# A change to a kernel

A Trainium2 kernel in raw Bass. Each change is traced through the code before it is run; then its result is given, and at the end why.

## The inputs

From the reference program:

~~~python
D_MODEL = 1024
BATCH = 1
SEQ = 256
DEPTH = 2
N_HEADS = 16
HEAD_DIM = D_MODEL // N_HEADS
N_MIXERS = 2
GRID_W = 64
NA_ROWS = 8
NA_COLS = 16
DIL_GROUPS = ((128, 1), (512, 4), (2048, 16))
N_GROUPS = len(DIL_GROUPS)
BAND_BLOCK = 128
D_FF = -(-8 * D_MODEL // (3 * 256)) * 256
RMS_EPS = 1e-6
NEG_INF = -1e30
N_A_LAYERS = (DEPTH + 1) // 2
N_B_LAYERS = DEPTH // 2
DEPTH_2 = 1
CTX_LEN = 256
N_MOD = 6
ADA_SCALE = 0.5
LN_EPS = 1e-5
DN_ALPHA = (2 * DEPTH_2) ** 0.25
DN_BETA = (8 * DEPTH_2) ** -0.25
SSD_HEADS = 8
SSD_HEAD_DIM = 64
SSD_INNER = SSD_HEADS * SSD_HEAD_DIM
SSD_GROUPS = 2
SSD_STATE = 128
SSD_CONV = 3
SSD_CHUNK = 128
SSD_XBC = SSD_INNER + 2 * SSD_GROUPS * SSD_STATE
RWKV_HEADS = 4
RWKV_HEAD_DIM = 64
RWKV_WIDTH = RWKV_HEADS * RWKV_HEAD_DIM
RWKV_DECAY_LORA = 64
RWKV_ICLR_LORA = 64
RWKV_GATE_LORA = 128
RWKV_COLS = 3 * RWKV_WIDTH + 2 * RWKV_DECAY_LORA + 2 * RWKV_ICLR_LORA + RWKV_GATE_LORA
RWKV_LNX_EPS = 64e-5
GLA_HEADS = 4
GLA_KEY_DIM = 32
def setup_inputs(seed=0):
    out = dict(first_inputs(seed))
    for name, value in second_inputs(seed + 1).items():
        if name != "x":
            out[name + "_2"] = value
    return out
def setup_inputs(seed=0):
    import zlib
    import numpy as np
    out = dict(_drawn_inputs(seed))
    spreads = {}
    factors = {'ctx_2': 16.051,
     'c_ctx_2': 5.481,
     'ada_b_2': 2.754,
     'ssd_conv_b_2': 56.67,
     'ssd_dt_bias_2': 37.24,
     'ssd_a_log_2': 30.752,
     'ssd_d_2': 170.854,
     'ssd_norm_w_2': 45.488,
     'rwkv_mu_2': 3.347,
     'rwkv_w0_2': 11.426,
     'rwkv_w2_2': 58.982,
     'rwkv_a0_2': 8.0,
     'rwkv_a2_2': 7.732,
     'rwkv_kk_2': 200.0,
     'rwkv_ka_2': 6.956,
     'rwkv_rk_2': 5.953,
     'rwkv_lnx_w_2': 200.0,
     'rwkv_lnx_b_2': 200.0,
     'gla_gu_2': 17.46,
     'gla_gb_2': 24.003,
     'gla_norm_w_2': 200.0,
     'ln2_b_2': 2.804}
    for name, (base, spread) in spreads.items():
        noise = np.random.default_rng([zlib.crc32(name.encode()), seed]).standard_normal(out[name].shape)
        drawn = base * np.exp(spread * noise) if base else spread * noise
        out[name] = jnp.asarray(drawn.astype(out[name].dtype))
    for name, factor in factors.items():
        out[name] = (out[name] * factor).astype(out[name].dtype)
    return out
~~~

## The kernel

This version passes the check below. Parts that the changes do not touch are left out, as marked.

~~~python
from contextlib import ExitStack
import numpy as np
import concourse.bass as bass
from concourse import mybir
F32 = mybir.dt.float32
F32R = mybir.dt.float32r
I32 = mybir.dt.int32
ALU = mybir.AluOpType
ACT = mybir.ActivationFunctionType
X = mybir.AxisListType.X
P = 128
D = 1024
KC = D // P
SEQ = 256
# ... lines 15 to 18 left out
HEADS = 16
HD = 64
# ... lines 21 to 24 left out
GROUPS = 3
# ... lines 26 to 44 left out
DIL_W = 384
# ... lines 46 to 57 left out
def weave_order(steps, j_rw, jobs):
# ... lines 59 to 93 left out
    order += tail + [("ssd_pre", 3)] + [("turn", t) for t in range(4)]
# ... lines 95 to 97 left out
SECOND_USE = {
# ... lines 99 to 104 left out
    "spare_n": ("dil_pT", 32), "spare_end": ("dil_pv", 16), "spare_of": ("dil_o", 16), "spares": ("dil_max", 48),
# ... lines 106 to 110 left out
def constants():
# ... lines 112 to 171 left out
    nd = np.zeros((P, NT, DIL_W), np.float32)
# ... lines 173 to 188 left out
def program(nc, d, out, names):
    ctx = ExitStack()
    sems = {}
    def S(name):
        name = SECOND_USE.get(name, (name, 0))[0]
        if name not in sems:
            sems[name] = ctx.enter_context(nc.semaphore(name))
        return sems[name]
    def at(name, n):
        return S(name), SECOND_USE.get(name, (name, 0))[1] + n
# ... lines 199 to 204 left out
    def alloc(*shape, dt=F32):
        n = int(np.prod(shape))
        a = mem[:, top[0]:top[0] + n]
        top[0] += -(-n // 8) * 8
        high[0] = max(high[0], top[0])
        assert top[0] <= MEM, (top[0], shape)
        if dt is not F32:
            a = a.bitcast(dt)
        names_ = "abcd"[:len(shape)]
        if len(shape) > 1:
            a = a.rearrange(f"p ({' '.join(names_)}) -> p {' '.join(names_)}",
                            **{k: v for k, v in zip(names_[1:], shape[1:])})
        return a
# ... lines 218 to 222 left out
    def bank(b, n=512, off=0):
        return psum[:, b, off:off + n]
# ... lines 225 to 228 left out
    cst = alloc(sum(n for _, n in names.values()))
# ... lines 230 to 258 left out
    oT = xn.rearrange("p t c -> p (t c)").rearrange("p (c s) -> p c s", c=KC)
# ... lines 260 to 265 left out
    def split_product(pe, out, lhs, rhs, start, stop, **kw):
        for k, (a, b) in enumerate(((0, 0), (0, 1), (1, 0))):
# ... lines 268 to 297 left out
    def hi_act(act, n, i=None):
# ... lines 299 to 303 left out
        act.activation(w_hi[n % HI][:, 0, :], ring[:, n % SLOTS, :], ACT.Copy).then_inc(S("w_hi"), 1)
# ... lines 305 to 389 left out
    def by_residue(a):
        return a.rearrange("p (i r) -> p r i", r=4)
    def residues(a):
        return a.rearrange("p (r i) -> p r i", r=4)
    def rms_hi_act(act, gain, first, turned=False):
        k = norm_n["act"]
        norm_n["act"] += 1
        for q in range(4):
            act.wait_ge(S("norm_turned"), 4 * k + q + 1)
            for c in (2 * q, 2 * q + 1):
                o, i = x_hi[:, c, :], turned_bank(first, c)
                if turned:
                    o, i = residues(o), by_residue(i)
                act.activation(o, i, ACT.Copy, scale=gain[:, c:c + 1]).then_inc(S("norm_T"), 1)
# ... lines 404 to 410 left out
    def rms_lo_dve(dve, gain, first, turned=False):
        k = norm_n["dve"]
        norm_n["dve"] += 1
        for c in range(KC):
            dve.wait_ge(S("norm_T"), KC * k + c + 1)
            o, i, hi = x_lo[:, c, :], turned_bank(first, c), x_hi_f[:, c, :]
            if turned:
                o, i, hi = residues(o), by_residue(i), residues(hi)
# ... lines 419 to 477 left out
    def experts_sp(sp, n, up, down):
# ... lines 479 to 485 left out
        with sp.Fori(1, (n - 1) // 2) as i:
            for j in range(2):
                srcs = list(up(2 * i + 1 + j)) + [down(2 * i + j)]
                for m, w in enumerate(srcs):
# ... lines 490 to 531 left out
        down(1, 7, None, 1, False, False)
        with pe.Fori(1, (n - 1) // 2) as i:
            for j in range(2):
                up(2 * i + (1 + j), 2 + 3 * j, i, False)
                down(2 * i + j, 4 + 3 * j, i, j, False, False)
        pe_items[0] = n0 + 3 * n
        if late:
            late(pe)
        down(n - 1, 3 * n - 1, None, 0, False, True)
    def experts_act(act, tag, n, base, late=None):
        eb = EX_BASE[tag]
        def hi(m, i):
            hi_act(act, base + m, i)
        def silu(e, used, first):
            act.wait_ge(S("item_used"), used)
            if not first:
                act.wait_ge(S("ex_hid"), e + eb)
            act.activation(gate_act, bank(0), ACT.Silu).then_inc(S("ex_silu"), 1)
        hi(2, None)
        silu(0, base + 1, True)
        for m in (3, 4):
            hi(m, None)
        def pair(i, last):
            for j in range(2):
                silu(2 * i + (1 + j), 6 * i + (base + 3 * (1 + j)), False)
                for m in range(1 if last and j else 3):
                    hi(5 + 3 * j + m, i)
                if late and last and j == 0:
                    late(act)
        pairs = (n - 1) // 2
        with act.Fori(0, pairs - 1) as i:
            pair(i, False)
        pair(pairs - 1, True)
    def experts_dve(dve, tag, n, base, beside=None, late=None):
        eb = EX_BASE[tag]
        cb = {"ff0": 0, "ff1": 2 * N_FF}[tag]
        def lo(m, i):
            lo_dve(dve, base + m, i)
        def one(e, used, parity):
            dve.wait_ge(S("ex_silu"), e + (eb + 1))
            done = 2 * e + cb
            dve.wait_ge(S("item_used"), used)
            dve.tensor_tensor(gate_act, gate_act, bank(1), ALU.mult).then_inc(S("ex_chain"), 1)
            dve.wait_ge(S("ex_chain"), done + 1)
            dve.tensor_copy(hid_hi[:, parity, :], gate_act).then_inc(S("ex_chain"), 1)
            dve.wait_ge(S("ex_chain"), done + 2)
            dve.tensor_tensor(hid_lo[:, parity, :], gate_act, hid_hi_f[:, parity, :], ALU.subtract
                              ).then_inc(S("ex_hid"), 1)
        lo(2, None)
        one(0, base + 2, 0)
        for m in (3, 4):
            lo(m, None)
        def pair(i, last):
            for j in range(2):
                lo(5 + 3 * j, i)
                one(2 * i + (1 + j), 6 * i + (base + 3 * (1 + j) + 1), (1 + j) % 2)
                if not (last and j):
                    for m in (1, 2):
                        lo(5 + 3 * j + m, i)
                if late and last and j == 0:
                    late(dve)
                if beside and not last:
                    for m in range(2):
                        beside(dve, i, 2 * j + m)
        pairs = (n - 1) // 2
        with dve.Fori(0, pairs - 1) as i:
            pair(i, False)
        pair(pairs - 1, True)
    qT, kT, v_tok = alloc(KC, SEQ), alloc(KC, SEQ), alloc(NT, D)
    na_bias = alloc(HEADS, 6, GRID_W)
    na_p = alloc(2, 2, SEQ)
    na_pT = alloc(2, 4, P)
    na_s = alloc(2, 2, SEQ)
    na_max = alloc(2 * HEADS)
    na_sum = alloc(2 * HEADS)
    na_inv = alloc(2 * HEADS)
    na_window = gate_act[:, 0:GRID_W]
    assert top[0] <= split_at
    top[0] = base_top
    dil_qk = [[alloc(GROUPS, 2, SEQ) for _ in range(2)] for _ in range(2)]
# ... lines 612 to 618 stand in the diff
    xw_hi = both("xw_hi", top[0], KC, P)[1]
    xw_lo = both("xw_lo", top[0] + KC * P, KC, P)[1]
    top[0] += 2 * KC * P
    neg_dist = [mem[:, MEM - 4 * SEQ:][:, 0:DIL_W], hid.rearrange("p a b -> p (a b)")[:, 0:DIL_W]]
    assert top[0] <= split_at
    NA_QKV = 0
    NA_WO = 12
    FF0 = 16
    DIL_QKV = FF0 + 3 * N_FF
    DIL_WO = DIL_QKV + 12 * GROUPS
    FF1 = DIL_WO + 4
    MOD = FF1 + 3 * N_FF
    def moved(eng, m):
        eng.wait_ge(S(f"qkv_moved{m % 2}"), m // 2 + 1)
    NA_ITEMS = [(hb, kind) for hb in range(4) for kind in range(3)]
    PAIRS2 = HEADS
    NA_START = [6 * (q // 4) + 5 + (0, 1, 3, 4)[q % 4] for q in range(PAIRS2)]
    NA_SLOTS = range(NA_START[-1] + 4)
    def heads2(q):
        return q // 4, q // 2 % 2, q % 2
    def na_pe(pe):
        def product(m, half, w):
            o = bank(6 + m % 2, SEQ, half * SEQ)
            hs = slice(half * P, (half + 1) * P)
            for c in range(KC):
                if m + half == 0:
                    x_part(pe, "na", c)
                if NA_ITEMS[m][1] < 2:
                    lhs, rhs = [a[:, c, hs] for a in w], (x_hi[:, c, :], x_lo[:, c, :])
                else:
                    lhs, rhs = (x_hi[:, c, hs], x_lo[:, c, hs]), [a[:, c, :] for a in w]
                ins = split_product(pe, o, lhs, rhs, c == 0, c == KC - 1)
            return ins
        def scores(q):
            hb, hp, t = heads2(q)
            moved(pe, 3 * hb)
            moved(pe, 3 * hb + 1)
            if q >= 2:
                pe.wait_ge(*at("na_biased", q - 1))
            for x in range(2):
                r = slice(HD * x, HD * x + HD)
                ins = pe.matmul(bank(2 * (q % 2) + x, SEQ), qT[r, 2 * hb + hp, t * P:(t + 1) * P],
                                kT[r, 2 * hb + hp, :], start=True, stop=True)
            ins.then_inc(S("na_scores"), 1)
        def turn(q):
            pe.wait_ge(*at("na_scaled", q + 1))
            if q:
                pe.wait_ge(*at("na_pT", q))
            for x in range(2):
                for kc in range(2):
                    ins = pe.transpose(bank(4, P, (2 * x + kc) * P), na_p[:, q % 2, x, kc * P:(kc + 1) * P], ident)
            ins.then_inc(S("na_turned"), 1)
        def values(q):
            hb, hp, t = heads2(q)
            pe.wait_ge(*at("na_pT", q + 1))
            moved(pe, 3 * hb + 2)
            if q:
                pe.wait_ge(*at("na_o", q))
            for kc in range(2):
                for x in range(2):
                    h = 4 * hb + 2 * hp + x
                    ins = pe.matmul(psum[HD * x:HD * x + HD, 5, 0:P], v_tok[:, kc, h * HD:(h + 1) * HD],
                                    na_pT[:, q % 2, 2 * x + kc, :], start=kc == 0, stop=kc == 1)
            ins.then_inc(S("na_pv"), 1)
        for s in NA_SLOTS:
            m, half = divmod(s, 2)
            if m < len(NA_ITEMS):
                if half == 0:
                    w = take_split(pe, KC, 256)
                    if m >= 2:
                        pe.wait_ge(S(f"qkv_moved{m % 2}"), m // 2)
                ins = product(m, half, w)
                if half == 1:
                    ins.then_inc(S("item_used"), 1)
            for q in range(PAIRS2):
                if s == NA_START[q] + 3:
                    values(q)
                elif s == NA_START[q] + 2:
                    turn(q)
                elif s == NA_START[q]:
                    scores(q)
    def na_move(eng, m):
        hb, kind = NA_ITEMS[m]
        eng.wait_ge(S("item_used"), NA_QKV + m + 1)
        src = bank(6 + m % 2).rearrange("p (a b) -> p a b", a=2)
        if kind == 2:
            return v_tok[:, :, 256 * hb:256 * hb + 256], src, 1.0
        return (qT, kT)[kind][:, 2 * hb:2 * hb + 2, :], src, (HD ** -0.5, 1.0)[kind]
    def na_act(act):
        def exp(q):
            act.wait_ge(*at("na_max", q + 1))
            if q >= 2:
                act.wait_ge(*at("na_turned", q - 1))
            for x in range(2):
                u = 2 * q + x
                act.activation(na_p[:, q % 2, x, :], na_s[:, q % 2, x, :], ACT.Exp, bias=na_max[:, u:u + 1],
                               accum_out=na_sum[:, u:u + 1]).then_inc(S("na_exp"), 1)
        for s in NA_SLOTS:
            m, half = divmod(s, 2)
            if half == 1 and m < len(NA_ITEMS) and m % 2 == 0:
                dst, src, f = na_move(act, m)
                act.activation(dst, src, ACT.Copy, scale=f).then_inc(S("qkv_moved0"), 1)
            for q in range(PAIRS2):
                if s == NA_START[q] + 3:
                    hb, hp, t = heads2(q)
                    act.wait_ge(*at("na_pv", q + 1))
                    act.activation(oT[:, 2 * hb + hp, t * P:(t + 1) * P], bank(5, P), ACT.Copy).then_inc(S("na_o"), 1)
                elif s == NA_START[q]:
                    exp(q)
            if half == 1 and m < len(NA_ITEMS):
                hi_act(act, NA_QKV + m + HI)
    def na_dve(dve):
        def bias(hb):
            if hb == 0:
                dve.wait_ge(S("na_bias_in"), 48)
            b = na_bias[:, 4 * hb:4 * hb + 4].rearrange("p h j k -> p (h j) k")
            dve.tensor_tensor(b, b, bc(na_window, 1, 24), ALU.add).then_inc(S("na_bias_ready"), 1)
        def biased(q):
            hb, hp, t = heads2(q)
            b, h = 2 * (q % 2), 4 * hb + 2 * hp
            dve.wait_ge(S("na_bias_ready"), hb + 1)
            dve.wait_ge(*at("na_scores", q + 1))
            if q >= 2:
                dve.wait_ge(*at("na_exp", 2 * q - 2))
            dve.tensor_tensor(na_s[:, q % 2], psum[:, b:b + 2, 0:SEQ],
                              na_bias[:, h:h + 2, 2 - 2 * t:6 - 2 * t, :].rearrange("p h a b -> p h (a b)"), ALU.add
                              ).then_inc(S("na_biased"), 1)
            dve.wait_ge(*at("na_biased", q + 1))
            dve.tensor_reduce(na_max[:, 2 * q:2 * q + 2], na_s[:, q % 2], X, ALU.max, negate=True
                              ).then_inc(S("na_max"), 1)
        def scaled(q):
            dve.wait_ge(*at("na_exp", 2 * q + 2))
            link(dve, "dve", dve.reciprocal(na_inv[:, 2 * q:2 * q + 2], na_sum[:, 2 * q:2 * q + 2]))
            for x in range(2):
                p = na_p[:, q % 2, x, :]
                ins = dve.tensor_scalar(p, p, na_inv[:, 2 * q + x:2 * q + x + 1], None, ALU.mult)
            ins.then_inc(S("na_scaled"), 1)
        for s in NA_SLOTS:
            m, half = divmod(s, 2)
            if half == 1 and m < len(NA_ITEMS) and m % 2 == 1:
                dst, src, f = na_move(dve, m)
                dve.tensor_scalar(dst, src, f, None, ALU.mult).then_inc(S("qkv_moved1"), 1)
            for q in range(PAIRS2):
                if s == NA_START[q] + 2:
                    dve.wait_ge(*at("na_turned", q + 1))
                    if q >= 2:
                        dve.wait_ge(*at("na_pv", q - 1))
                    dve.tensor_copy(na_pT[:, q % 2], bank(4).rearrange("p (a b) -> p a b", a=4)
                                    ).then_inc(S("na_pT"), 1)
                elif s == NA_START[q] + 1:
                    scaled(q)
                elif s == NA_START[q]:
                    biased(q)
            if half == 1 and m < len(NA_ITEMS):
# ... lines 773 to 783 stand in the diff
            kind = DIL_ITEMS[n][2]
            o = bank(6 + m % 2, SEQ, half * SEQ)
            hs = slice(half * P, (half + 1) * P)
            if DIL_ITEMS[n][1:] == (2, 2):
                if half == 0:
                    hs = slice(HD, HD + P)
                else:
                    if n < 9:
                        pe.wait_ge(*at("x_wrapped", 4))
                    for c in range(KC):
                        ins = split_product(pe, o, (xw_hi[:, c, :], xw_lo[:, c, :]), [a[:, c, :] for a in w], c == 0,
                                            c == KC - 1)
                    return ins
            for c in range(KC):
                if n + half == 0:
                    x_part(pe, "dil", c)
                if kind < 2:
                    lhs, rhs = [a[:, c, hs] for a in w], (x_hi[:, c, :], x_lo[:, c, :])
                else:
                    lhs, rhs = (x_hi[:, c, hs], x_lo[:, c, hs]), [a[:, c, :] for a in w]
                ins = split_product(pe, o, lhs, rhs, c == 0, c == KC - 1)
            return ins
        def scores(q):
            hb, hp, t = heads2(q)
            moved(pe, 12 + dil_item(hb, GROUPS - 1, 0))
            moved(pe, 12 + dil_item(hb, GROUPS - 1, 1))
            if q >= 2:
                pe.wait_ge(*at("dil_biased", 2 * q - 2))
            qt, kt = dil_qk[hb % 2]
            for x in range(2):
                r = slice(HD * x, HD * x + HD)
                pe.matmul(bank(2 * (q % 2) + x, SEQ), qt[r, 0, hp, t * P:(t + 1) * P], kt[r, 0, hp, :], start=True, stop=True)
            for k in range(2):
                for y in range(2):
                    for x in range(2):
                        r, o = slice(HD * x, HD * x + HD), (x + y) % 2
                        own = slice(t * P + HD * o, t * P + HD * o + HD)
                        g = 1 + (k + o) % 2
# ... lines 822 to 840 stand in the diff
                for x in range(2):
# ... lines 842 to 851 stand in the diff
        for s in SLOTS2:
            n, half = divmod(s, 2)
            if n < len(DIL_ITEMS):
                if half == 0:
                    w = take_split(pe, KC, 256)
                    pe.wait_ge(S(f"qkv_moved{n % 2}"), (12 + n) // 2)
                ins = product(n, half, w)
# ... lines 859 to 870 stand in the diff
        hb, g, kind = DIL_ITEMS[n]
        m = 12 + n
        eng.wait_ge(S("item_used"), DIL_QKV + n + 1)
        if hb >= 2:
            eng.wait_ge(*at("dil_pv" if kind == 2 else "dil_scores", 4 * (hb - 1)))
        src = bank(6 + m % 2).rearrange("p (a b) -> p a b", a=2)
        if kind < 2:
            yield dil_qk[hb % 2][kind][:, g], src, HD ** -0.5 if kind == 0 else 1.0
        elif g == 0:
            yield dil_v[hb % 2][:, 0], src, 1.0
        elif g == 1:
            for o in range(2):
                rows = slice(HD * o, HD * o + HD)
                yield dil_v[hb % 2][rows, 1 + o], src[rows], 1.0
        else:
            yield dil_v[hb % 2][0:HD, 2], src[0:HD], 1.0
            for t in range(NT):
                yield dil_v[hb % 2][HD:P, 1, t], src[HD:P, 1 - t], 1.0
    def dil_act(act):
        def exp(q, x):
            u = 2 * q + x
            act.wait_ge(*at("dil_max", u + 1))
            if u >= 2:
                act.wait_ge(*at("dil_turned", u - 1))
            act.activation(dil_p[:, x, :], dil_s[:, x, :], ACT.Exp, bias=dil_max[:, u:u + 1],
# ... lines 896 to 904 stand in the diff
                for dst, src, f in dil_move(act, n):
                    ins = act.activation(dst, src, ACT.Copy, scale=f)
                ins.then_inc(S("qkv_moved0"), 1)
            for q in range(PAIRS2):
                if s == START[q] + 1:
                    exp(q, 0)
                    exp(q, 1)
                elif s == START[q] + 3:
# ... lines 913 to 919 stand in the diff
                                   bank(5, P, DIL_W).rearrange("p (r i) -> p r i", r=2), ACT.Copy).then_inc(S("dil_o"), 1)
            if half == 1 and n < len(DIL_ITEMS):
                hi_act(act, DIL_QKV + n + HI)
    def dil_dve(dve):
        def biased(q, x):
            hb, hp, t = heads2(q)
            u = 2 * q + x
            dve.wait_ge(*at("dil_scores", q + 1))
            if u >= 2:
                dve.wait_ge(*at("dil_exp", u - 1))
            dve.scalar_tensor_tensor(dil_s[:, x, :], neg_dist[t], slope(4 * hb + 2 * hp + x),
                                     bank(2 * (q % 2) + x, DIL_W), ALU.mult, ALU.add
                                     ).then_inc(S("dil_biased"), 1)
            dve.wait_ge(*at("dil_biased", u + 1))
            dve.tensor_reduce(dil_max[:, u:u + 1], dil_s[:, x, :], X, ALU.max, negate=True
                              ).then_inc(S("dil_max"), 1)
        def scaled(q, x):
            u = 2 * q + x
            dve.wait_ge(*at("dil_exp", u + 1))
            link(dve, "dve", dve.reciprocal(dil_inv[:, u:u + 1], dil_sum[:, u:u + 1]))
            dve.tensor_scalar(dil_p[:, x, :], dil_p[:, x, :], dil_inv[:, u:u + 1], None, ALU.mult
                              ).then_inc(S("dil_scaled"), 1)
        dve.wait_ge(S("stage_in"), 16 * 2)
        for s in SLOTS2:
            n, half = divmod(s, 2)
            if half == 1 and n < len(DIL_ITEMS) and n % 2 == 1:
                for dst, src, f in dil_move(dve, n):
                    ins = dve.tensor_scalar(dst, src, f, None, ALU.mult)
                ins.then_inc(S("qkv_moved1"), 1)
            for q in range(PAIRS2):
                if s == START[q] + 2:
                    scaled(q, 0)
                    scaled(q, 1)
                elif s == START[q]:
                    biased(q, 0)
                    biased(q, 1)
            if half == 1 and n < len(DIL_ITEMS):
                lo_dve(dve, DIL_QKV + n + HI)
    def o_split_act(act, done, item):
        for k, cs in enumerate((slice(0, 6), slice(6, 8))):
            act.wait_ge(*at(done, (12, 16)[k]))
            act.wait_ge(S("item_used"), item)
            act.activation(x_hi[:, cs, :], oT[:, cs, :], ACT.Copy).then_inc(S("x_hi"), 1)
        for n in range(3, 4 + EARLY):
            hi_act(act, item + n)
    def o_split_dve(dve, key, item):
        for k, cs in enumerate((slice(0, 6), slice(6, 8))):
            dve.wait_ge(S("x_hi"), HI_NO[key] + k + 1)
            dve.tensor_tensor(x_lo[:, cs, :], oT[:, cs, :], x_hi_f[:, cs, :], ALU.subtract).then_inc(S("x_split"), 1)
        for n in range(3, 4 + EARLY):
            lo_dve(dve, item + n)
    def gain_load(act, src, k):
        act.dma_start(gain_b, src.to_broadcast([P, D])).then_inc(S("gain_b"), 16)
    def g_row(name, layer):
        return d[name][layer:layer + 1, :]
    def block1_sp(sp):
        sp.wait_ge(S("x_in"), 16)
        W = d["na_w_qkv"][0]
        for hb, kind in NA_ITEMS:
            load(sp, cols(W, 256 * (4 * kind + hb)), KC, 256)
        for i in range(4):
            load(sp, d["na_w_o"][0].rearrange("(c p) n -> p c n", p=P)[:, :, 256 * i:256 * i + 256], KC, 256)
        ffn_sp(sp, 0)
        W = d["dil_w_qkv"][0]
        for hb, g, kind in DIL_ITEMS:
            load(sp, cols(W, 256 * (12 * g + 4 * kind + hb)), KC, 256)
        for i in range(4):
            load(sp, d["dil_w_o"][0].rearrange("(c p) n -> p c n", p=P)[:, :, 256 * i:256 * i + 256], KC, 256)
        ffn_sp(sp, 1)
    def ffn_sp(sp, layer):
        def up(e):
            return [d[n][layer].rearrange("(p c) n -> p c n", p=P)[:, :, bass.ds(e * FF_TILE, FF_TILE)]
                    for n in ("ffn_w_gate", "ffn_w_up")]
        def down(e):
            return d["ffn_w_down"][layer].rearrange("(e p c) n -> e p c n", p=P, c=2)[bass.ds(e, 1)].rearrange(
                "e p c n -> (e p) c n")
        experts_sp(sp, N_FF, up, down)
    def block1_pe(pe):
        pe.wait_ge(S("consts"), 16 * 3)
        rms_turn_pe(pe, 6)
        na_pe(pe)
        rows_product(pe, "wo0", (0, 6))
        rms_turn_pe(pe, 0)
        experts_pe(pe, "ff0", N_FF)
# ... lines 1004 to 1008 left out
    def block1_act(act):
        act.dma_start(x_tok, d["x"][0].rearrange("(t p) c -> p t c", p=P)).then_inc(S("x_in"), 16)
        for k, n in enumerate(("norm_mix_pre", "norm_ffn_pre")):
# ... lines 1012 to 1037 left out
        for t in range(NT):
            src = d["neg_dist"][:, t * DIL_W:(t + 1) * DIL_W]
# ... lines 1040 to 1044 left out
        o_split_act(act, "dil_o", DIL_WO)
# ... lines 1046 to 1156 left out
    def mod_pe(pe):
        pe.wait_ge(S("mod_used"), N_ROWS1)
        for g, (j, v, half) in enumerate(MOD_SUMS):
# ... lines 1160 to 1164 left out
    def mod_dve(dve):
        for g, (j, v, half) in enumerate(MOD_SUMS):
# ... lines 1167 to 1194 left out
    def mod2_pe(pe):
# ... lines 1196 to 1199 left out
        for m, j in enumerate((3, 4)):
# ... lines 1201 to 1220 left out
    def mix_jobs():
        for n, (c0, w, kind) in enumerate(mix_items):
# ... lines 1223 to 1249 left out
        c0, width, kind = mix_items[n]
# ... lines 1251 to 1272 left out
    def mix_move(eng, m):
# ... lines 1274 to 1276 left out
        else:
            eng.wait_ge(S("mix_half"), sum(1 for j in MIX_JOBS[:m + 1] if j[1] < j[2] - 1))
# ... lines 1279 to 1285 left out
        if m % 2 == 0:
            ins = nc.scalar.activation(dst, src, ACT.Copy, scale=f)
# ... lines 1288 to 1306 left out
    def shift_act(act, j):
        act.wait_ge(S("shift_coef"), 1)
        mix_moved(act, J_RW + j)
        for s in range(2):
            act.activation(rwT[:, j, s * 256:s * 256 + 256], rw_in[:, j, s * 256:s * 256 + 256], ACT.Copy,
# ... lines 1312 to 1363 left out
    def gla_pe(pe):
# ... lines 1365 to 1377 left out
        for dr in range(2):
# ... lines 1379 to 1382 left out
            for a, t in enumerate((2, 3)):
# ... lines 1384 to 1405 left out
            for n in range(8):
                if n < 7:
                    if n >= 1:
                        pe.wait_ge(S("gl_E_n"), 7 * dr + n)
                    for a, t in enumerate((2, 3)):
# ... lines 1411 to 1445 left out
    def gla_act(act):
# ... lines 1447 to 1452 left out
        for dr in range(2):
# ... lines 1454 to 1461 left out
            act.activation(gl_kt, bank(4).rearrange("p (t c) -> p t c", t=TILES), ACT.Copy).then_inc(S("gl_kt"), 1)
# ... lines 1463 to 1570 left out
    def mixed_pe(pe):
        gla = gla_pe(pe)
        for what, n in ORDER:
# ... lines 1574 to 1581 left out
            elif what == "turn":
                ssd_turn_pe(pe, n)
    def mixed_act(act):
        gla = gla_act(act)
        for what, n in ORDER:
# ... lines 1587 to 1598 left out
            elif what == "turn":
# ... lines 1600 to 1656 left out
    def ssd_pre_pe(pe, n):
# ... lines 1658 to 1660 left out
        for dr in range(2):
            for n, lhs in enumerate((C(f"cum{dr}"), C(f"rest{dr}"), C("ones"))):
# ... lines 1663 to 1687 left out
    def ssd_turn_act(act, t):
        act.wait_ge(S("sd_turn"), t + 1)
        act.activation(xs_tok[:, t, :], bank(2 * (t % 2)), ACT.Copy).then_inc(S("sd_turn_out"), 1)
        act.activation(b_tok[:, t, :], bank(2 * (t % 2) + 1, 256), ACT.Copy).then_inc(S("sd_turn_out"), 1)
# ... lines 1692 to 1781 left out
    def ssd_act(act):
        act.dma_start(tri.rearrange("p a b -> p (a b)"), d["tri_masks"]).then_inc(S("stage_in"), 16)
        for dr in range(2):
            act.wait_ge(S("sd_adds"), dr + 1)
            act.activation(sd_h[:, dr, 0, :], bank(3 + dr), ACT.Copy).then_inc(S("sd_h_n"), 1)
        for t in range(NT):
            for h in range(8):
                ins = act.activation(y_mix[:, t, 64 * h:64 * h + 64], xs_tok[:, 2 + t, 64 * h:64 * h + 64], ACT.Copy,
# ... lines 1790 to 1792 left out
        def xdt(m):
# ... lines 1794 to 1796 left out
            for h in range(8):
                ins = act.activation(sd_xdt[:, m % 2, 64 * h:64 * h + 64], xs_tok[:, 2 + t, 64 * h:64 * h + 64], ACT.Copy,
# ... lines 1799 to 1937 left out
    AV_NO = {m: 3 * u[0] + {0: 0, 1: 1}[u[2]] + (u[1] == "rk") for m, u in enumerate(RK_UNITS) if u[1] in ("k", "rk")}
    LEVELS = 6
    def rwkv_prep_pe(pe):
# ... lines 1941 to 1992 left out
        for dr in range(2):
            pe.wait_ge(S("rk_bk"), dr + 1)
            for n, (rows, b) in enumerate(((bT, 6), (kd, 4))):
# ... lines 1996 to 2002 left out
    def rwkv_prep_act(act):
# ... lines 2004 to 2006 left out
        act.activation(v_t, psum[:, 4:6, :].rearrange("p b (t c) -> p (b t) c", t=2), ACT.Copy).then_inc(S("rk_vt"), 1)
# ... lines 2008 to 2028 left out
        act.activation(rk_g, bank(5).rearrange("p (t c) -> p t c", t=NT), ACT.Copy).then_inc(S("rk_vt"), 1)
# ... lines 2030 to 2037 left out
        for dr in range(2):
            for n, (dst, b) in enumerate(((btok, 6), (ktok, 4))):
                act.wait_ge(S("rk_turn"), 2 * dr + n + 1)
                act.activation(dst[dr], psum[:, b:b + 2, :].rearrange("p b (t c) -> p (b t) c", t=2), ACT.Copy
                               ).then_inc(S("rk_turned"), 1)
    def rwkv_prep_dve(dve):
# ... lines 2044 to 2074 left out
        for dr in range(2):
            for k, ((t, c), (t2, c2)) in enumerate(zip(steps(dr)[:-1], steps(dr)[1:])):
# ... lines 2077 to 2084 left out
    def rwkv_a_pe(pe):
        pe.wait_ge(S("rk_turned"), 4)
        for m, (dr, kind, tp) in enumerate(RK_UNITS):
# ... lines 2088 to 2106 left out
        dr, kind, tp = RK_UNITS[m]
# ... lines 2108 to 2124 left out
    def rwkv_a_act(act):
        for w, j in enumerate((0, 1, 3, 4)):
            act.wait_ge(S("rk_AV"), j + 1)
            tp = w % 2
            act.activation(w1[w // 2][:, 2 * tp:2 * tp + 2, :], bank(2 + w % 2).rearrange("p (t n) -> p t n", t=2), ACT.Copy
                           ).then_inc(S("rk_w1"), 1)
    def rwkv_a_dve(dve):
        for m, (dr, kind, tp) in enumerate(RK_UNITS):
# ... lines 2133 to 2210 left out
    def rwkv_levels_act(act):
        for n in range(1, LEVELS):
            for u in range(4):
# ... lines 2214 to 2217 left out
                act.activation(rows_of(xf[u % 2]), bank(u % 2).rearrange("p (q i) -> p q i", i=HD), ACT.Copy
# ... lines 2219 to 2238 left out
    def rwkv_scan_pe(pe):
# ... lines 2240 to 2247 left out
        for k in range(8):
            at_k = [steps(dr)[k] for dr in range(2)]
            for dr, (t, c) in enumerate(at_k):
# ... lines 2251 to 2258 left out
            for dr, (t, c) in enumerate(at_k):
# ... lines 2260 to 2274 left out
            for dr, (t, c) in enumerate(at_k):
# ... lines 2276 to 2280 left out
            for dr, (t, c) in enumerate(at_k):
# ... lines 2282 to 2288 left out
            for dr, (t, c) in enumerate(at_k):
# ... lines 2290 to 2295 left out
    def rwkv_scan_dve(dve):
# ... lines 2297 to 2299 left out
        for k in range(8):
            at_k = [steps(dr)[k] for dr in range(2)]
            for dr, (t, c) in enumerate(at_k):
# ... lines 2303 to 2307 left out
            for dr, (t, c) in enumerate(at_k):
# ... lines 2309 to 2313 left out
            for dr, (t, c) in enumerate(at_k):
# ... lines 2315 to 2322 left out
    def fade_act(act, k):
        for dr in range(2):
            act.wait_ge(S("rk_state"), 2 * k + dr + 1)
            for a in range(2):
                ins = act.activation(faded[dr][:, a, :], st[dr][:, a, :], ACT.Copy, scale=dec[:, dr, a, k:k + 1])
# ... lines 2328 to 2362 left out
    out_hi_f, out_hi = zip(*(both(f"out_hi{i}", a, 1, SLOT)
                             for i, a in enumerate((stage_top - 9 * ALL, ab_at, tf_at, free_slot[0]))))
# ... lines 2365 to 2371 left out
    def out_turn_pe(pe, k, b):
        if k == 2:
            pe.wait_ge(S("o_T"), 2)
        for j, c in enumerate(OUT_PAIRS[k]):
# ... lines 2376 to 2378 left out
    def out_w_act(act, i, h):
        n, at_h = W_OUT + i, slice(1024 * h, 1024 * h + 1024)
        act.wait_ge(S(f"slot_loaded{n % SLOTS}"), 16 * (n // SLOTS + 1))
        act.activation(out_hi[i][:, 0, at_h], ring[:, n % SLOTS, at_h], ACT.Copy).then_inc(S("w_hi"), 1)
    def out_turned_act(act, k, b):
        c = OUT_PAIRS[k][0]
        act.wait_ge(S("o_turned"), k + 1)
        act.activation(y_hi[:, c:c + 2, :], bank(b).rearrange("p (c s) -> p c s", c=2), ACT.Copy).then_inc(S("o_T"), 1)
        if k == 2:
            act.wait_ge(S("x_split"), X_NO["wo2"] + 1)
        if k < 3:
            act.activation(y_plain[k % 2], bank(b), ACT.Copy).then_inc(S("o_T"), 1)
# ... lines 2391 to 2416 left out
    def wo_part(pe, i, t, pairs, first, last):
        w = [a[:, 0, :].rearrange("p (c w) -> p c w", c=KC) for a in (out_hi[i], out_lo[i])]
        o, tok = banks(4 + 2 * t, 2)[:, 256 * i:256 * i + 256], slice(t * P, (t + 1) * P)
        for k in pairs:
            for m, c in enumerate(OUT_PAIRS[k]):
# ... lines 2422 to 2586 left out
    def rows_hi_act(act):
        for t in range(NT):
            ins = act.activation(xr_hi[:, t * KC:(t + 1) * KC, :], xn[:, t, :].rearrange("p (i c) -> p c i", c=KC), ACT.Copy)
# ... lines 2590 to 2690 left out
    def spare_end_pe(pe):
# ... lines 2692 to 2694 left out
        for n, rhs in enumerate((C("cum0"), ident)):
# ... lines 2696 to 2764 left out
        kind, n = PAIRS[k]
# ... lines 2766 to 2768 left out
    def moe_sp(sp):
# ... lines 2770 to 2773 left out
        def up_rows(k, n, xs):
            for x in xs:
                for m, w in enumerate(("exp_w1_2", "exp_w3_2")):
# ... lines 2777 to 2780 left out
        for k, (kind, n) in enumerate(PAIRS):
# ... lines 2782 to 2797 left out
    def moe_pool(pool):
# ... lines 2799 to 2803 left out
        for k, (kind, n) in enumerate(PAIRS):
# ... lines 2805 to 2808 left out
            for x in range(2):
                for m, w in enumerate(("exp_w1_2", "exp_w3_2")):
# ... lines 2811 to 2817 left out
    def gather_pe(pe, b, u):
# ... lines 2819 to 2824 left out
        for i in range(2):
            for t in range(NT):
                for m, rows in enumerate((xr_hi, xr_lo)):
# ... lines 2828 to 2830 left out
    def loaded(k, name, n):
        if PAIRS[k][0] == "spare":
            return at("spare_" + name, n * (PAIRS[k][1] + 1))
        return at(f"{name}{k % 2}", n * sum(kind == "own" for kind, _ in PAIRS[k % 2:k + 1:2]))
# ... lines 2835 to 2885 left out
        kind, n = PAIRS[k]
# ... lines 2887 to 3068 left out
def packed(v):
# ... lines 3070 to 3080 left out
    at = (RPB_C * (5 - half) + NA_COLS - 1 - c)[:, None, None, None] + RPB_R * RPB_C * np.arange(HEADS)[:, None, None]
    at = at + RPB_C * np.arange(6)[:, None] + np.arange(GRID_W)
# ... lines 3083 to 3093 left out
    return {"vcol": np.concatenate(list(cols_.values()), 1), "vrow": np.concatenate(list(rows_.values()), 1),
# ... lines 3095 to 3112 left out
~~~

## The check

Each version is built for the chip and then run in the instruction-level simulator with its race detector on. The run must end, and the outputs must be finite and agree with the reference within bounds. A version can fail by a data race, a semaphore race, a deadlock, NaN or inf, wrong values, a read of memory that it has not written, or a refusal by the build. The simulator fills memory that was never written with NaN and refuses most reads of bytes that still belong to an earlier tile.

## Change 1, to the kernel above

~~~diff
--- before.py
+++ after.py
@@ -612,7 +612,8 @@
     dil_v = [alloc(GROUPS, NT, SEQ) for _ in range(2)]
     dil_s = alloc(2, DIL_W)
     dil_p = alloc(2, DIL_W)
-    dil_pT = alloc(2, DIL_W)
+    DIL_RING = 6
+    dil_pT = alloc(DIL_RING, 2, DIL_W)
     dil_max = alloc(2 * HEADS)
     dil_sum = alloc(2 * HEADS)
     dil_inv = alloc(2 * HEADS)
@@ -773,11 +774,14 @@
                 lo_dve(dve, NA_QKV + m + HI)
                 if m % 3 == 1:
                     bias(m // 3)
-    DIL_ITEMS = [(hb, g, kind) for hb in range(4) for kinds in ((0, 1), (2,)) for g in range(GROUPS) for kind in kinds]
-    START = [18 * (q // 4) + 12 + ((0, 4, 9, 13) if q < 12 else (0, 4, 7, 10))[q % 4] for q in range(PAIRS2)]
-    SLOTS2 = range(START[-1] + 7)
+    DIL_ITEMS = [(hb, g, kind) for hb, kinds in ((0, (0, 1)), (0, (2,)), (1, (0, 1)), (1, (2,)), (2, (0, 1)), (3, (0, 1)),
+                                                 (2, (2,)), (3, (2,))) for g in range(GROUPS) for kind in kinds]
+    DIL_AT = {item: n for n, item in enumerate(DIL_ITEMS)}
+    START = [12, 16, 21, 25, 30, 34, 39, 43, 48, 51, 54, 57, 60, 63, 66, 69]
+    VALUES = [max(s + 5, 2 * DIL_AT[q // 4, GROUPS - 1, 2] + 2 + q % 4) for q, s in enumerate(START[:12])] + [72, 72, 73, 74]
+    SLOTS2 = range(VALUES[-1] + 1)
     def dil_item(hb, g, kind):
-        return 9 * hb + (2 * g + kind if kind < 2 else 6 + g)
+        return DIL_AT[hb, g, kind]
     def dil_pe(pe):
         def product(n, half, w):
             m = 12 + n
@@ -822,19 +826,21 @@
                         ins = pe.matmul(psum[HD * o:HD * o + HD, 2 * (q % 2) + x, SEQ + HD * k:SEQ + HD * k + HD],
                                         qt[r, g, hp, own], kt[r, g, hp, own], start=True, stop=True)
             ins.then_inc(S("dil_scores"), 1)
-        def turn(q, x):
+        def turn(q, x, read):
             u = 2 * q + x
             pe.wait_ge(*at("dil_scaled", u + 1))
             if q:
                 pe.wait_ge(*at("dil_pT", u - 1))
-                if x:
-                    pe.wait_ge(*at("dil_o", q))
+            if x and read:
+                pe.wait_ge(*at("dil_o", read))
             for j in range(3):
                 ins = pe.transpose(bank(4 + x, P, j * P), dil_p[:, x, j * P:(j + 1) * P], ident)
             ins.then_inc(S("dil_turned"), 1)
-        def values(q):
+        def values(q, turns):
             hb, hp, t = heads2(q)
-            pe.wait_ge(*at("dil_pT", 2 * q + 2))
+            pe.wait_ge(*at("dil_pT", turns))
+            if q:
+                pe.wait_ge(*at("dil_o", q))
             moved(pe, 12 + dil_item(hb, GROUPS - 1, 2))
             v = dil_v[hb % 2]
             for j in range(4):
@@ -842,10 +848,10 @@
                     e = slice(2 * HD * hp + HD * x, 2 * HD * hp + HD * x + HD)
                     if j < 2:
                         cols_, lhs = slice(0, P), v[:, 0, j, e]
-                        rhs = dil_pT[:, x, j * P:(j + 1) * P]
+                        rhs = dil_pT[:, q % DIL_RING, x, j * P:(j + 1) * P]
                     else:
                         cols_, lhs = slice(HD * (j - 2), HD * (j - 1)), v[:, j - 1, t, e]
-                        rhs = dil_pT[:, x, SEQ + HD * (j - 2):SEQ + HD * (j - 1)]
+                        rhs = dil_pT[:, q % DIL_RING, x, SEQ + HD * (j - 2):SEQ + HD * (j - 1)]
                     ins = pe.matmul(psum[HD * x:HD * x + HD, 5, DIL_W + cols_.start:DIL_W + cols_.stop], lhs, rhs,
                                     start=j == 0, stop=j >= 2, skip_group_check=True)
             ins.then_inc(S("dil_pv"), 1)
@@ -859,12 +865,13 @@
                 if half == 1:
                     ins.then_inc(S("item_used"), 1)
             for q in range(PAIRS2):
+                if s == VALUES[q]:
+                    values(q, sum(s > a + 3 for a in START) + sum(s > a + 4 for a in START))
+            for q in range(PAIRS2):
                 if s == START[q] + 3:
-                    turn(q, 0)
+                    turn(q, 0, 0)
                 elif s == START[q] + 4:
-                    turn(q, 1)
-                elif s == START[q] + 6:
-                    values(q)
+                    turn(q, 1, sum(v <= s for v in VALUES))
                 elif s == START[q]:
                     scores(q)
     def dil_move(eng, n):
@@ -896,9 +903,9 @@
                            accum_out=dil_sum[:, u:u + 1]).then_inc(S("dil_exp"), 1)
         def turned(q, x):
             act.wait_ge(*at("dil_turned", 2 * q + x + 1))
-            if q:
-                act.wait_ge(*at("dil_pv", q))
-            act.activation(dil_pT[:, x, :], bank(4 + x, DIL_W), ACT.Copy).then_inc(S("dil_pT"), 1)
+            if q >= DIL_RING:
+                act.wait_ge(*at("dil_pv", q - DIL_RING + 1))
+            act.activation(dil_pT[:, q % DIL_RING, x, :], bank(4 + x, DIL_W), ACT.Copy).then_inc(S("dil_pT"), 1)
         for s in SLOTS2:
             n, half = divmod(s, 2)
             if half == 1 and n < len(DIL_ITEMS) and n % 2 == 0:
@@ -913,7 +920,8 @@
                     turned(q, 0)
                 elif s == START[q] + 4:
                     turned(q, 1)
-                elif s == START[q] + 6:
+            for q in range(PAIRS2):
+                if s == VALUES[q]:
                     hb, hp, t = heads2(q)
                     act.wait_ge(*at("dil_pv", q + 1))
                     act.activation(by_residue(oT[:, 2 * hb + hp, :])[:, 2 * t:2 * t + 2],
~~~

### Trace

1. Hunks in order.
- H1: `dil_pT` grows from (2, 384) to (6, 2, 384) words, 3840 words more; SBUF `top`.
- H2: `DIL_ITEMS` reordered, `START` fixed, new `VALUES`, `SLOTS2`, `dil_item` by lookup; touches `dil_qk`, `dil_v`, banks 6/7, `qkv_moved0/1`, `item_used`.
- H3: `turn` waits on `dil_o` for `read`; `values` waits `dil_pT` for `turns` and `dil_o` for `q`; banks 4, 5.
- H4: `rhs` from ring slot `q % 6`.
- H5: PE issues `values` at `VALUES[q]`, before the turns of that slot.
- H6: `turned` waits `dil_pv >= q-5`, writes slot `q % 6`.
- H7: ACT copy of bank 5 into `oT` moves to `VALUES[q]`.

2. Item numbers. n 0-5 hb0 q/k, 6-8 hb0 v, 9-14 hb1 q/k, 15-17 hb1 v, 18-23 hb2 q/k, 24-29 hb3 q/k, 30-32 hb2 v, 33-35 hb3 v. Total 36, as `12 * GROUPS`. Item n occupies slots 2n, 2n+1; the last ends at 71. `block1_sp` loads by `DIL_ITEMS`, so weights follow the new order. The test `n < 9` for `x_wrapped` still picks n=8, the first (2,2) item.

3. `VALUES`. The last v items are 8, 17, 32, giving bases 18, 36, 66.
- q0..3: max(17,18)=18, 21, 26, 30.
- q4..7: max(35,36)=36, 39, 44, 48.
- q8..11: 66, 67, 68, 69. q12..15: 72, 72, 73, 74.
`SLOTS2` is 0..74; the last turn is 69+4=73, inside. Values stay in q order, so `dil_pv` and `dil_o` counts keep their meaning.

4. Are q/k moved before `scores`? q8 at slot 48 needs item 23 (slots 46, 47); q12 at 60 needs item 29 (ends 59); q4 at 30 needs item 14 (ends 29). `moved(pe, 12+22)` waits `qkv_moved0 >= 18`, `moved(pe, 35)` waits `qkv_moved1 >= 18`; the two parities cover items 18-23. For values, q8 at 66 needs item 32 (moved at 65), q12 at 72 item 35 (moved at 71). The wait names one parity only; the other item (31, 34) is covered by `pe.wait_ge(S(f"qkv_moved{n % 2}"), (12 + n) // 2)` of item n+2 for 31: item 33 starts at slot 66 before values(8), count 22 covers m=43. Item 34 (m=46, ACT) has no item 36 behind it, and values(12) waits `moved(pe, 47)` on `qkv_moved1` only. Is item 34 then unordered? It is moved by ACT at slot 69; values(12) waits `dil_o >= 12`, whose copy ACT issues at slot 69 after that move, and `dil_pT >= turns`. turns at 72: s>a+3 holds for 15 starts (69+3=72 fails), s>a+4 for 15, total 30, including turned(14,1) at slot 70. ACT's queue is strict FIFO per the Trainium skill, PSUM — Partial Sum Buffer; a later ACT increment follows the move. For hb1, item 16 is covered by item 18 at slot 36.

5. Overwrites of `dil_qk` and `dil_v`. `dil_move` waits count `4 * (hb - 1)`. hb2 q/k first moved at slot 37 needs scores 4, issued at 25. hb3 q/k first moved at slot 49 needs `dil_scores >= 8`, issued at 43. hb2 v at 61 needs `dil_pv >= 4` (slot 30); hb3 v at 67 needs 8 (slot 48). All producers sit in earlier slots, so no cycle, and hb2 scores (48-57) read `dil_qk[0]` while hb3 writes `dil_qk[1]`.

6. Ring slots. turned(q) at START+3 needs `dil_pv >= q-5`.
- q6 at 42 needs 1 (slot 18). q12 at 63 needs 7: values(6) at 44. q13 at 66 needs 8: slot 48.
- q14 at 69 needs 9: values(8) at 66. q15 at 72 needs 10: values(9) at 67.
Live at slot 66: q8..q13, six slots, 2,3,4,5,0,1. No overlap. `turns` covers own writes: q1 at 21 gives 2+2=4; q0 at 18 gives 2; q3 at 30 gives 4+4=8; q14 at 73 gives 16+15=31 ≥ 30; q15 at 74 gives 32. All counted copies lie in earlier slots.

7. Bank 5 holds turn(q,1) output (cols 0:384) and values output (384:512). Four pairings:
- PE values write against ACT turned(·,1) read: `dil_pT >= turns` covers every earlier turn.
- PE values write against ACT `dil_o` read: `dil_o >= q`.
- PE turn(q,1) against `dil_o` read: `read` counts values with v ≤ s, all issued earlier on PE. At 67, turn(13,1) waits `dil_o >= 10`. ACT at slot 67 issues turned(13,1) first, waiting `dil_turned >= 28`, and only then the copy for q=9 in the second loop.

8. That last pairing is followed. START[13]=63, so turn(13,1) is at slot 67. VALUES[9]=max(51+5, 66+1)=67. PE slot 67: product, values(9, ..), then turn(13, 1, read) with read = count of VALUES ≤ 67 = q0..q9 = 10; `pe.wait_ge(*at("dil_o", 10))`. The tenth `dil_o` increment is the ACT copy for q=9. ACT slot 67, per H7: the first `for q` loop runs `turned(13, 1)`, `act.wait_ge(*at("dil_turned", 28))`; the new second loop with `s == VALUES[q]` comes after. `dil_turned` reaches 28 only by turn(13,1), u=27, which stands behind the PE wait. PE waits for ACT's copy, ACT waits for PE's transposes: a cycle.

9. Is there an earlier coincidence? turn(·,1) slots are 16, 20, 25, 29, 34, 38, 43, 47, 52, 55, 58, 61, 64, 67, 70, 73. VALUES are 18, 21, 26, 30, 36, 39, 44, 48, 66, 67, 68, 69, 72, 72, 73, 74. First common slot is 67; 73 is a second (turn(15,1), values(14), read 15). Can another increment meet `dil_o`? `SECOND_USE` maps `spare_of` onto `dil_o` from base 16, in the later expert stage, which PE and ACT never reach; lines 100-104 are left out. Slot 66: values(8), then turn(13,0) with read 0; ACT turned(13,0), then copy q=8, giving `dil_o` 9, which lets values(9) go. So the count stops at 9.

10. Other places. turn's `dil_pT >= u-1` keeps the transposes behind the copy of turn u-2 from the same bank. `dil_p` and `dil_s` are single per x: at spacing 3, exp(q+1) at START+4 comes within ACT's loop after turned(q,1), waiting `dil_turned >= u-1`, issued by PE in the same slot; biased(q+1) at START+3 follows exp(q). Earlier slots run.

11. Space. Visible block: `dil_qk` 6144, `dil_v` 3072, `dil_s`+`dil_p` 1536, `dil_pT` 4608, 96, `xw` 2048 = 17504 words, up from 13664. The NA block uses 4096+2048+6144+3072+96 = 15456 words under the same `assert top[0] <= split_at`. The new total exceeds that by 2048 words; `split_at` and `base_top` are left out, so the limit cannot be formed.

12. Weighing. No race is found before slot 67. The assertion of step 11 would fire first if space ran short, but the printed lines do not show it. The cycle of step 8 is certain on every schedule: PE holds at `dil_o >= 10`, ACT at `dil_turned >= 28`. The forecast is a deadlock at slot 67 of the dilated attention.

Verdict before the run: it deadlocks (chance of passing: 3 in 100).

### Result

The version deadlocked.

~~~text
DeadlockException: Deadlock detected!
simulate(): machine quiescent with 17 timeline(s) still parked — deadlock:
  Core 0: ACT waits for PE, PE waits for ACT.
  The program has branches, so an instruction said to be still to come may never run.
  Core 0: ACT is stuck at I-11881 (EventSemaphore, just before kernel.py:908): dil_turned (Sem134) is 27 and must be >= 28. PE I-4612 (Matmult, kernel.py:837) would add 1, but co
~~~

## Trying a fix

Step 8's cycle: ACT waits `dil_turned` 28 (now 27) in `turned(13, 1)`; PE holds `turn(13, 1)` for `dil_o` 10, a copy behind ACT's wait. Slots 72 and 73 repeat it. ACT must copy before turning, as PE issues `values` first; the bank 5 waits stay.

~~~diff
--- before.py
+++ after.py
@@ -914,4 +914,10 @@
                 ins.then_inc(S("qkv_moved0"), 1)
             for q in range(PAIRS2):
+                if s == VALUES[q]:
+                    hb, hp, t = heads2(q)
+                    act.wait_ge(*at("dil_pv", q + 1))
+                    act.activation(by_residue(oT[:, 2 * hb + hp, :])[:, 2 * t:2 * t + 2],
+                                   bank(5, P, DIL_W).rearrange("p (r i) -> p r i", r=2), ACT.Copy).then_inc(S("dil_o"), 1)
+            for q in range(PAIRS2):
                 if s == START[q] + 1:
                     exp(q, 0)
@@ -921,10 +927,4 @@
                 elif s == START[q] + 4:
                     turned(q, 1)
-            for q in range(PAIRS2):
-                if s == VALUES[q]:
-                    hb, hp, t = heads2(q)
-                    act.wait_ge(*at("dil_pv", q + 1))
-                    act.activation(by_residue(oT[:, 2 * hb + hp, :])[:, 2 * t:2 * t + 2],
-                                   bank(5, P, DIL_W).rearrange("p (r i) -> p r i", r=2), ACT.Copy).then_inc(S("dil_o"), 1)
             if half == 1 and n < len(DIL_ITEMS):
                 hi_act(act, DIL_QKV + n + HI)
~~~

`values(q)` counts only `dil_pT` copies from earlier slots, so the copy for q never needs ACT work behind it. At slot 72 the copy for 12 frees `values(13)` before `turned(15, 0)`; at 73 the copy for 14 frees `turn(15, 1)`. All counts stay. The remaining risk is a fault hidden so far in the larger `dil_pT` area or the later stages, whose lines are left out; a pass is likelier. Chance of passing: 84 in 100.

The patched version passed the check.

The pass confirms that the moved ACT loop ends the cycle at slot 67, leaves no wait unmet at slots 72 and 73, and meets the bounds and the race checks; the patched version was not run on a chip. The patch cures the fault: no wait is dropped or added, and the ring, the item order and `VALUES` all stay. ACT's `exp` and `turned` now follow its copy wherever they share a slot.

## Why change 1 failed

The rule: where two in-order queues wait on each other within one slot, neither may put an increment that the other waits for behind a wait that only work behind the other's own wait can meet. Before the change both engines walked one loop over q, and `values(q)` at `START[q] + 6` stood before `turn(q + 1, 1)`, whose slot is always later. A chip would hang too: the Trainium skill, PSUM — Partial Sum Buffer, gives ScalarE's queue as strict FIFO.

The trace in hindsight. The forecast was right. Step 8 decided it. The counts of steps 4 and 6 recount correctly. One slip: step 7 announces "Four pairings" but lists three. Step 9 looked only for slots shared with `turn(·,1)` and so missed slot 72, where `values(13)` needs `dil_o` 13 while ACT would sit in `turned(15, 0)`. Step 11 rested on the left-out `split_at`; the run reached the simulator, so the space doubt is settled. Step 4 leaned on FIFO issue order for item 34; the patched version moves the `dil_o` copy but still issues it after that item's move in slot 69.

To carry over. When a schedule is reshaped so that two stages can fall into the same slot, list the slots where they coincide. For each wait there, find the instruction that makes the increment, and check that nothing ahead of it in its own queue waits for work that stands behind the first wait.
